# A change to a kernel

A Trainium2 kernel in raw Bass. Each change is traced through the code before it is run; then its result is given, and at the end why.

## The inputs

From the reference program:

~~~python
D_MODEL = 1024
BATCH = 1
SEQ = 512
DEPTH = 2
N_A_LAYERS = DEPTH // 2
N_B_LAYERS = DEPTH - N_A_LAYERS
GDN_HEADS = 8
GDN_DK = 128
GDN_DV = 128
GDN_QK_WIDTH = GDN_HEADS * GDN_DK
GDN_V_WIDTH = GDN_HEADS * GDN_DV
GDN_CONV = 4
GDN_CHUNK = 64
GDN_IN_WIDTH = 2 * GDN_QK_WIDTH + 2 * GDN_V_WIDTH + 2 * GDN_HEADS
FOX_HEADS = 16
FOX_HD = 64
FOX_WIDTH = FOX_HEADS * FOX_HD
FOX_QBLOCK = 128
KV_WIDTH = 2 * FOX_WIDTH + FOX_HEADS
D_FF = int(math.ceil(8 * D_MODEL / 3 / 256) * 256)
RMS_EPS = 1e-6
DEPTH_2 = 1
CHUNK = 64
ROPE_THETA = 10000.0
NEG_INF = -1e30
A_HEADS = 8
A_HEAD_DIM = 64
A_WIDTH = A_HEADS * A_HEAD_DIM
IDX_HEADS = 8
IDX_DIM = 64
IDX_ROPE_DIM = 32
TOPK_MAX = 256
SPARSE_Q_BLOCK = 32
B_HEADS = 8
B_NOPE_DIM = 64
B_ROPE_DIM = 32
B_QK_DIM = B_NOPE_DIM + B_ROPE_DIM
B_V_DIM = 64
B_WIDTH = B_HEADS * B_V_DIM
Q_LORA = 384
KV_LORA = 256
DENSE_Q_BLOCK = 128
D_MIX = A_WIDTH + B_WIDTH
_drawn_inputs = setup_inputs
def setup_inputs(seed=0):
    out = dict(first_inputs(seed))
    for name, value in second_inputs(seed + 1).items():
        if name != "x":
            out[name + "_2"] = value
    return out
def setup_inputs(seed=0):
    import zlib
    import numpy as np
    out = dict(_drawn_inputs(seed))
    spreads = {}
    factors = {'norm_gain_2': 8.0,
     'a_q_norm_2': 8.0,
     'a_k_norm_2': 8.0,
     'b_q_latent_norm_2': 8.0,
     'b_kv_latent_norm_2': 8.0,
     'w_uq_2': 2.952,
     'b_q_norm_2': 8.0,
     'b_k_norm_2': 8.0}
    for name, (base, spread) in spreads.items():
        noise = np.random.default_rng([zlib.crc32(name.encode()), seed]).standard_normal(out[name].shape)
        drawn = base * np.exp(spread * noise) if base else spread * noise
        out[name] = __import__('jax').numpy.asarray(drawn.astype(out[name].dtype))
    for name, factor in factors.items():
        out[name] = (out[name] * factor).astype(out[name].dtype)
    return out
~~~

## The kernel

This version passes the check below. Parts that the changes do not touch are left out, as marked.

~~~python
import math
from contextlib import ExitStack
import numpy as np
import concourse.bass as bass
from concourse import mybir
F32 = mybir.dt.float32
F32R = mybir.dt.float32r
ALU = mybir.AluOpType
ACT = mybir.ActivationFunctionType
AX_X = mybir.AxisListType.X
P = 128
D = 1024
# ... lines 13 to 28 left out
LEVELS = 6
STAGES = [("qkv", 12), ("z", 4), ("gout", 4), ("fin0", FT), ("fout0", FT // 2), ("fk", 4), ("fv", 4),
          ("fq", 4), ("fo", 4), ("fin1", FT), ("fout1", FT // 2), ("in2", 8), ("uq", 2), ("ukv", 1),
          ("in2b", 8), ("out2", 4)]
BASE = {}
NSLOT = 0
for _name, _count in STAGES:
    BASE[_name] = NSLOT
    NSLOT += _count
CONSTS = [("ident", 128), ("upto", 512), ("strict", 128), ("tril", 128), ("negcausal", 128), ("negchunk", 128),
# ... lines 39 to 44 left out
NMASK = LEVELS + 2
IN2_BLOCKS = [(2560, 3016), (3016, 3304), (2048, 2560), (0, 512), (512, 1024), (1024, 1536), (1536, 2048), (3304, 3816)]
KB = 1024
# ... lines 48 to 54 left out
AT_ARENA = 132 * KB
def program(nc, x_in, wpack, wba, wf, gains, convw, vecs, consts, masks, out):
    ctx = ExitStack()
    with ctx:
# ... lines 59 to 62 left out
        def sem(name):
            if name not in sems:
                sems[name] = ctx.enter_context(nc.semaphore(name))
            return sems[name]
# ... lines 67 to 77 left out
        PS = ctx.enter_context(nc.psum_tensor("PS", [P, 8, 512], F32))
        def const(name):
            a, n = CAT[name]
            return csb[:, a:a + n]
        ident = const("ident")
        ones = const("upto")[:, 128:256]
# ... lines 84 to 89 left out
        w_hi, w_lo, w_used = sem("w_hi"), sem("w_lo"), sem("w_used")
        w_loaded = [sem("w_loaded0"), sem("w_loaded1")]
        def act_split(n, static=None, i=0):
# ... lines 93 to 95 left out
            if q >= 2:
                act.wait_ge(w_used, q - 1 + 2 * i)
            act.activation(whi[q % 2][:, :], wraw[q % 2][:, :], ACT.Copy).then_inc(w_hi, 1)
# ... lines 99 to 109 left out
        class Norm:
# ... lines 111 to 139 left out
            def act_first(self):
# ... lines 141 to 149 left out
                nc.scalar.activation(wshi[:, :], wsraw[:, :], ACT.Copy).then_inc(sem("ws_hi"), 1)
# ... lines 151 to 174 left out
        class Turn:
# ... lines 176 to 189 left out
            def act_tile(self, t):
                for half in range(2):
                    nc.scalar.wait_ge(sem("turn_ps"), self.n0 + 2 * t + half + 1)
                    nc.scalar.activation(hT_hi[:, 4 * half:4 * half + 4, t * P:(t + 1) * P],
                                         PS[:, 2 * t + half, :].rearrange("p (k c) -> p k c", k=4),
                                         ACT.Copy).then_inc(sem("turn_hi"), 1)
# ... lines 196 to 214 left out
        class Mix:
            def __init__(self, nth, stage, nslots, g):
                self.n0, self.m0 = TT * nth, (TT - 1) * nth
                self.b, self.ns, self.g = BASE[stage], nslots, g
                self.ss, self.ms, self.rt, self.r = (stat(TT) for _ in range(4))
            def mix_ready(self, eng, t):
                if t < TT - 1:
                    eng.wait_ge(sem("mix_sum"), self.m0 + t + 1)
                else:
                    eng.wait_ge(w_used, self.b + self.ns)
            def pe_slot(self, n, first, final, lhi, llo, ready=None, tiles=range(TT)):
                q = n % 2
                for t in tiles:
# ... lines 228 to 242 left out
                    if t == tiles[-1] and TT - 1 in tiles:
                        last.then_inc(w_used, 1)
# ... lines 245 to 291 left out
        GOUT = Mix(0, "gout", 4, 1)
# ... lines 293 to 300 left out
        def feat_slot(q, wait_slot, rhs=None):
# ... lines 302 to 308 left out
            last.then_inc(w_used, 1)
        def feat_tile(n, t):
# ... lines 311 to 318 left out
            if t == TT - 2:
                last.then_inc(w_used, 1)
        def tok_slot(n, k0, nk, cols, bank0, first, final, hi=None, lo=None, tiles=range(TT)):
# ... lines 322 to 332 left out
            if tiles[-1] == TT - 1:
                last.then_inc(w_used, 1)
        qkvT = at("qkvT", AT_ARENA, [P, 3 * GH, SEQ])
        zs = at("zs", AT_ARENA + 48 * KB, [P, TT, D])
# ... lines 337 to 345 left out
        def pe_qkv_step(i):
            for p in range(2):
                nc.tensor.wait_ge(w_lo, BASE["qkv"] + p + 1 + 2 * i)
                nc.tensor.wait_ge(sem("qkv_raw"), 4 * i + 2 * p - 2)
                feat_slot(p, None)
        def act_qkv_step(i, first):
            for p in range(2):
                nc.scalar.wait_ge(w_used, BASE["qkv"] + p + 1 + 2 * i)
                for h in range(2):
                    if not first:
                        nc.scalar.wait_ge(sem("qkv_conv"), 4 * i + 2 * p + h - 3)
                    nc.scalar.activation(cvb[2 * p + h][:, 3:3 + SEQ], PS[:, 2 * p + h, :],
                                         ACT.Copy).then_inc(sem("qkv_raw"), 1)
                act_split(2 + 2 * i + p, 2 + p, i)
                for h in range(2):
                    nc.scalar.wait_ge(sem("qkv_conv"), 4 * i + 2 * p + h + 1)
                    nc.scalar.activation(qkvT[:, bass.ds(4 * i + 2 * p + h, 1), :].rearrange("p a b -> p (a b)"),
                                         cva[h][:, :], ACT.Silu).then_inc(sem("qkv_silu"), 1)
# ... lines 364 to 366 left out
                for h in range(2):
                    j = 4 * i + 2 * p + h
                    v.wait_ge(sem("qkv_raw"), j + 1)
                    if not (first and p == 0):
                        v.wait_ge(sem("qkv_silu"), j - 1)
                    src = cvb[2 * p + h]
                    v.tensor_scalar(cva[h][:, :], src[:, 0:SEQ], cw[:, 0, bass.ds(j, 1)], None,
                                    ALU.mult).then_inc(sem("qkv_tap"), 1)
                    for tap in range(1, 4):
                        v.wait_ge(sem("qkv_tap"), 3 * j + tap)
                        v.scalar_tensor_tensor(out=cva[h][:, :], in0=src[:, tap:tap + SEQ],
                                               scalar=cw[:, tap, bass.ds(j, 1)], in1=cva[h][:, :], op0=ALU.mult,
                                               op1=ALU.add).then_inc(sem("qkv_conv" if tap == 3 else "qkv_tap"), 1)
        logitT = at("logitT", AT_ARENA + 88 * KB, [16, SEQ])
        def small_product(which, bank, done):
            nc.tensor.wait_ge(sem("ws_lo"), 1)
            o = PS[0:16, bank, :]
            for k in range(KT):
                w = (slice(None), slice(which * P + k * 16, which * P + (k + 1) * 16))
                nc.tensor.matmul(o, wshi[w], hT_hi[:, k, :], start=(k == 0), stop=False)
                nc.tensor.matmul(o, wshi[w], hT_lo[:, k, :], start=False, stop=False)
                last = nc.tensor.matmul(o, wslo[w], hT_hi[:, k, :], start=False, stop=(k == KT - 1))
            last.then_inc(sem(done), 1)
        def turn_logits(bank, nth, c=0):
            nc.tensor.wait_ge(sem("logitT"), nth)
            for t in range(TT):
                last = nc.tensor.transpose(PS[:, bank, c + t * 16:c + (t + 1) * 16], logitT[:, t * P:(t + 1) * P], ident[0:16, 0:16])
            last.then_inc(sem("logits"), 1)
        sqb = [b[:, 0:SEQ] for b in cva] + [b[:, 0:SEQ] for b in cvb]
        pick = stat(31)
        def pe_sums(j0, j1):
            for j in range(j0, j1):
                nc.tensor.wait_ge(sem("qk_sq"), j + 1)
                nc.tensor.matmul(PS[0:16, 6, :], pick[:, 15 - j:31 - j], sqb[j % 6], start=(j == 0),
                                 stop=(j == 15)).then_inc(sem("qk_ss"), 1)
        def pe_z():
            b, t = BASE["z"], nc.tensor
            for m in range(2):
                t.wait_ge(w_lo, b + m + 1)
                tok_slot(b + m, 4 * m, 4, 512, 4, m == 0, m == 1)
            t.wait_ge(sem("qkv_raw"), 3 * GH)
            t.wait_ge(w_lo, b + 3)
            tok_slot(b + 2, 0, 4, 512, 0, True, False)
            t.wait_ge(sem("z_silu"), 1)
            t.wait_ge(sem("pick"), 1)
            small_product(0, 4, "ba_logits")
            t.wait_ge(w_lo, b + 4)
            for c in range(TT):
                tok_slot(b + 3, 4, 4, 512, 0, False, True, tiles=[c])
                if c == 0:
                    turn_logits(7, 1)
                if c < TT - 1:
                    pe_sums(4 * c, 4 * c + 4)
        def act_squares(j0, j1):
            a = nc.scalar
            for j in range(j0, j1):
                if j >= 6:
                    a.wait_ge(sem("qk_ss"), j - 5)
                a.activation(sqb[j % 6], qkvT[:, j, :], ACT.Square).then_inc(sem("qk_sq"), 1)
        def act_z():
            b, a = BASE["z"], nc.scalar
            act_split(b + 2)
            a.wait_ge(w_used, b + 2)
            a.activation(zs[:, :, 0:512], PS[:, 4:8, :], ACT.Silu).then_inc(sem("z_silu"), 1)
            act_split(b + 3)
            act_split(b + 4)
            a.wait_ge(sem("ba_logits"), 1)
            a.activation(logitT[:, :], PS[0:16, 4, :], ACT.Copy).then_inc(sem("logitT"), 1)
            a.wait_ge(sem("vec_in"), 32)
            a.activation(nea[:, :], alog, ACT.Exp).then_inc(gate_a, 1)
            a.wait_ge(sem("qkv_silu"), 3 * GH)
            act_squares(0, 6)
            a.wait_ge(sem("logits"), 1)
            a.activation(eb[:, :, :], gb[:, :, 0:8], ACT.Exp, scale=-1.0).then_inc(gate_a, 1)
            a.wait_ge(sem("gate_nab"), 1)
            a.activation(ee[:, :, :], nab[:, :, :], ACT.Exp).then_inc(gate_a, 1)
            a.wait_ge(gate_a, 3)
            a.activation(ln1[:, :, :], ee[:, :, :], ACT.Ln, bias=1.0).then_inc(gate_a, 1)
            act_squares(6, 16)
            a.wait_ge(sem("qk_ss"), 2 * GH)
# ... lines 447 to 453 stand in the diff
        def s32():
            return stat(TT * GH).rearrange("p (t h) -> p t h", t=TT)
        eb, eb1, beta, xa, xm, nab, ee, ln1, spl, g = (s32() for _ in range(10))
        nea = stat(GH)
        ex = stat(3 * 32)
        eG, eR, eL = (ex[:, 32 * i:32 * i + 32].rearrange("p (t h) -> p t h", t=TT) for i in range(3))
        n2s = stat(64)
        rqk_t = stat(64)
        rqk = stat(64)
        rqkv = rqk.rearrange("p (t j) -> p t j", t=TT)
        beG, rqeG, rqs = s32(), s32(), s32()
        gb = PS[:, 7, 0:64].rearrange("p (t j) -> p t j", t=TT)
        def bt(ap, shape):
            return ap.unsqueeze(len(ap.shape)).to_broadcast(shape)
        def rows(ap, n):
            return ap.unsqueeze(1).to_broadcast([P, n, ap.shape[1]])
        gate_a = sem("gate_a")
        def dve_gates():
            v = nc.vector
            v.wait_ge(gate_a, 2)
            v.tensor_scalar(eb1[:, :, :], eb[:, :, :], 1.0, None, ALU.add).then_inc(dve_step, 1)
            stepped()
            v.reciprocal(beta[:, :, :], eb1[:, :, :]).then_inc(dve_step, 1)
            v.tensor_tensor(xa[:, :, :], gb[:, :, 8:16], rows(dtb, TT), ALU.add).then_inc(dve_step, 1)
            stepped(2)
            v.tensor_scalar(xm[:, :, :], xa[:, :, :], 0.0, None, ALU.max).then_inc(dve_step, 1)
            stepped()
            v.scalar_tensor_tensor(out=nab[:, :, :], in0=xm[:, :, :], scalar=-2.0, in1=xa[:, :, :], op0=ALU.mult,
                                   op1=ALU.add).then_inc(sem("gate_nab"), 1)
            v.wait_ge(gate_a, 4)
            v.tensor_tensor(spl[:, :, :], xm[:, :, :], ln1[:, :, :], ALU.add).then_inc(dve_step, 1)
            stepped()
            v.scalar_tensor_tensor(out=g[:, :, :], in0=spl[:, :, :], scalar=-1.0, in1=rows(nea, TT), op0=ALU.mult,
                                   op1=ALU.mult).then_inc(sem("gate_g"), 1)
            v.wait_ge(sem("logits"), 2)
            v.tensor_scalar(n2s[:, :], PS[:, 7, 64:128], EPS, None, ALU.add).then_inc(sem("qk_ms"), 1)
            v.wait_ge(sem("qk_rt"), 1)
            v.reciprocal(rqk[:, :], rqk_t[:, :]).then_inc(dve_step, 1)
            stepped()
            v.tensor_scalar(rqs[:, :, :], rqkv[:, :, 0:8], GD ** -0.5, None, ALU.mult).then_inc(dve_step, 1)
            v.wait_ge(gate_a, 5)
            v.tensor_tensor(beG[:, :, :], beta[:, :, :], eG[:, :, :], ALU.mult).then_inc(dve_step, 1)
            stepped()
            v.tensor_tensor(rqeG[:, :, :], rqs[:, :, :], eG[:, :, :], ALU.mult).then_inc(dve_step, 1)
            stepped(2)
        def pe_gates():
            t = nc.tensor
            t.wait_ge(sem("gate_g"), 1)
            g2 = g.rearrange("p t h -> p (t h)")
            t.matmul(PS[:, 5, 0:32], const("upto")[:, 0:P], g2, start=True, stop=True)
            t.matmul(PS[:, 5, 32:64], const("strict"), g2, start=True, stop=True)
# ... lines 505 to 511 stand in the diff
        B["S"] = at("g_S", AT_GAIN, [P, GH, P])
        B["LT"] = [B["LT0"], B["LT1"]]
        msk = B["msk"]
        oss, oms, ort, orr = (stat(GH) for _ in range(4))
        def hs(hf):
            return slice(4 * hf, 4 * hf + 4)
        def bank(b):
            return PS[:, b, :].rearrange("p (h c) -> p h c", h=4)
        HB = [P, 4, P]
        def gw(eng, name, c, hf):
            eng.wait_ge(sem("g_" + name), 2 * c + hf + 1)
        def gl(eng, name, c, l, hf):
            eng.wait_ge(sem("g_" + name), 2 * (LEVELS * c + l - 1) + hf + 1)
        def gx(eng, name, c, l, hf):
            eng.wait_ge(sem("g_" + name), 2 * ((LEVELS - 1) * c + l - 1) + hf + 1)
        def g1(eng, name, c, hf):
            if c:
                eng.wait_ge(sem("g_" + name), 2 * (c - 1) + hf + 1)
        def group(name, b, hf, lhsT, rhs, transpose=False):
            for j in range(4):
                h = 4 * hf + j
                o = PS[:, b + hf, j * P:(j + 1) * P]
                if transpose:
                    last = nc.tensor.transpose(o, lhsT(h), ident)
                else:
                    last = nc.tensor.matmul(o, lhsT(h), rhs(h), start=True, stop=True)
            last.then_inc(sem("g_" + name), 1)
        def pe_chunk(c):
            t = nc.tensor
            ct = slice(c * P, (c + 1) * P)
            for hf in range(2):
                if c:
                    gw(t, "vn", c - 1, hf)
                    gl(t, "Pe", c - 1, LEVELS, hf)
                group("TK", 0, hf, lambda h: qkvT[:, GH + h, ct], None, True)
            for hf in range(2):
                if c:
                    g1(t, "oq", c - 1, hf)
                group("TV", 2, hf, lambda h: qkvT[:, 2 * GH + h, ct], None, True)
            for hf in range(2):
                gw(t, "mg", c, hf)
                if c:
                    gw(t, "o2", c - 1, hf)
                t.matmul(PS[:, 4 + hf, :], const("upto")[:, 0:P], B["mgP"][:, hs(hf), :], start=True,
                         stop=True).then_inc(sem("g_D"), 1)
            for hf in range(2):
                gw(t, "kn", c, hf)
                if c:
                    gw(t, "S", c - 1, hf)
                group("TKN", 6, hf, lambda h: B["kn"][:, h, :], None, True)
            for hf in range(2):
                gw(t, "knT", c, hf)
                group("KK", 0, hf, lambda h: B["knT"][:, h, :], lambda h: B["knT"][:, h, :])
                gw(t, "bv", c, hf)
                group("QK", 2, hf, lambda h: qkvT[:, h, ct], lambda h: B["knT"][:, h, :])
            for hf in range(2):
                gw(t, "A", c, hf)
                gw(t, "E", c, hf)
                group("TA", 4, hf, lambda h: B["A"][:, h, :], None, True)
                gw(t, "Aqk", c, hf)
                group("TQ", 6, hf, lambda h: B["Aqk"][:, h, :], None, True)
            for l in range(1, LEVELS + 1):
                for hf in range(2):
                    gl(t, "LT", c, l, hf)
                    if l == 1:
                        gw(t, "X0", c, hf)
                        gw(t, "XT0", c, hf)
                    else:
                        gx(t, "X", c, l - 1, hf)
                        gl(t, "XT", c, l - 1, hf)
                    group("Pm", 0, hf, lambda h: B["LT"][l % 2][:, h, :], lambda h: B["X"][:, h, :])
                for hf in range(2):
                    gl(t, "Pe", c, l, hf)
                    if l < LEVELS:
                        group("Xm", 2, hf, lambda h: B["XT"][:, h, :], lambda h: B["mgP"][:, h, :])
                    group("XTm", 4, hf, lambda h: B["mgP"][:, h, :], lambda h: B["XT"][:, h, :])
            if c:
                for hf in range(2):
                    gw(t, "AqkT", c, hf)
                    gw(t, "S", c - 1, hf)
                    group("KS", 6, hf, lambda h: B["knT"][:, h, :], lambda h: B["S"][:, h, :])
            for hf in range(2):
                g1(t, "r", c, hf)
                gl(t, "XT", c, LEVELS, hf)
                rhs = B["r"] if c else B["bv"]
                group("VN", 0, hf, lambda h: B["XT"][:, h, :], lambda h: rhs[:, h, :])
                if c:
                    group("QS", 2, hf, lambda h: qkvT[:, h, ct], lambda h: B["S"][:, h, :])
            for hf in range(2):
                gw(t, "vn", c, hf)
                gw(t, "AqkT", c, hf)
                group("O2", 4, hf, lambda h: B["AqkT"][:, h, :], lambda h: B["E"][:, h, :])
                if c < TT - 1:
                    gw(t, "kd", c, hf)
                    g1(t, "ks", c, hf)
                    group("SU", 6, hf, lambda h: B["kn"][:, h, :], lambda h: B["E"][:, h, :])
        def act_chunk(c):
            a = nc.scalar
            for hf in range(2):
                gw(a, "D", c, hf)
                if c:
                    gw(a, "SU", c - 1, hf)
                a.activation(B["E"][:, hs(hf), :], bank(4 + hf), ACT.Exp).then_inc(sem("g_E"), 1)
            for hf in range(2):
                gw(a, "TKN", c, hf)
                a.activation(B["knT"][:, hs(hf), :], bank(6 + hf), ACT.Copy).then_inc(sem("g_knT"), 1)
            for hf in range(2):
                gw(a, "TA", c, hf)
                if c:
                    gl(a, "LT", c - 1, LEVELS, hf)
                a.activation(B["AT"][:, hs(hf), :], bank(4 + hf), ACT.Copy).then_inc(sem("g_AT"), 1)
                gw(a, "TQ", c, hf)
# ... lines 624 to 629 stand in the diff
                    a.activation(B["mgP"][:, hs(hf), :], bank(hf), ACT.Copy).then_inc(sem("g_Pe"), 1)
                if c and l == 2:
                    act_root(c - 1)
            for hf in range(2):
                gw(a, "VN", c, hf)
                a.activation(B["E"][:, hs(hf), :], bank(hf), ACT.Copy).then_inc(sem("g_vn"), 1)
        def output(c):
            return qkvT[:, 0:GH, c * P:(c + 1) * P]
        def squared(c):
            return qkvT[:, GH:2 * GH, c * P:(c + 1) * P]
        def act_squared(c):
            a = nc.scalar
            g1(a, "o", c, 1) if c else gw(a, "o2", c, 1)
            a.activation(squared(c), output(c), ACT.Square).then_inc(sem("g_osq"), 1)
        def act_root(c):
            nc.scalar.wait_ge(sem("g_oms"), c + 1)
            nc.scalar.activation(ort[:, :], oms[:, :], ACT.Sqrt).then_inc(sem("g_ort"), 1)
        def dve_mean(c):
            v = nc.vector
            v.wait_ge(sem("g_osq"), c + 1)
            v.tensor_reduce(oss[:, :], squared(c), AX_X, ALU.add).then_inc(dve_step, 1)
            stepped()
            v.tensor_scalar(oms[:, :], oss[:, :], 1.0 / GD, EPS, ALU.mult, ALU.add).then_inc(sem("g_oms"), 1)
        def dve_gated(c):
            v = nc.vector
            v.wait_ge(sem("g_ort"), c + 1)
            v.reciprocal(orr[:, :], ort[:, :]).then_inc(dve_step, 1)
            stepped()
            v.tensor_tensor(output(c), output(c), bt(orr[:, :], [P, GH, P]), ALU.mult).then_inc(dve_step, 1)
            stepped()
# ... lines 660 to 676 stand in the diff
                                ALU.mult).then_inc(sem("g_M"), 1)
            for l in range(1, LEVELS + 1):
                for hf in range(2):
                    gw(p, "AT", c, hf)
                    if l > 2:
                        gl(p, "Pm", c, l - 2, hf)
                    p.tensor_tensor(B["LT"][l % 2][:, hs(hf), :], B["AT"][:, hs(hf), :], rows(msk[:, l + 1, :], 4),
                                    ALU.mult).then_inc(sem("g_LT"), 1)
                if l == 2:
                    for hf in range(2):
                        gw(p, "TKN", c, hf)
                        p.tensor_tensor(B["kn"][:, hs(hf), :], B["kn"][:, hs(hf), :], bt(eR[:, c, hs(hf)], HB),
                                        ALU.mult).then_inc(sem("g_kd"), 1)
            zc = zs[:, c, :].rearrange("p (h d) -> p h d", h=GH)
            p.wait_ge(sem("z_silu"), 2)
            p.tensor_tensor(zc, zc, rows(onorm, GH), ALU.mult).then_inc(sem("g_gz"), 1)
        def dve_chunk(c):
            v = nc.vector
            for hf in range(2):
                gw(v, "TK", c, hf)
                if c:
                    gw(v, "SU", c - 1, hf)
                v.tensor_tensor(B["kn"][:, hs(hf), :], bank(hf), bt(rqkv[:, c, 8 + 4 * hf:12 + 4 * hf], HB),
                                ALU.mult).then_inc(sem("g_kn"), 1)
            for hf in range(2):
                gw(v, "TV", c, hf)
                v.tensor_tensor(B["bv"][:, hs(hf), :], bank(2 + hf), bt(beta[:, c, hs(hf)], HB),
                                ALU.mult).then_inc(sem("g_bv"), 1)
            for hf in range(2):
                gw(v, "KK", c, hf)
                gw(v, "M", c, hf)
                v.tensor_tensor(B["A"][:, hs(hf), :], bank(hf), B["E"][:, hs(hf), :], ALU.mult).then_inc(dve_step, 1)
                stepped()
                v.tensor_tensor(B["A"][:, hs(hf), :], B["A"][:, hs(hf), :], bt(beta[:, c, hs(hf)], HB),
                                ALU.mult).then_inc(sem("g_A"), 1)
                gw(v, "QK", c, hf)
                v.tensor_tensor(B["Aqk"][:, hs(hf), :], bank(2 + hf), B["E"][:, hs(hf), :],
                                ALU.mult).then_inc(sem("g_Aqk"), 1)
            v.wait_ge(sem("msk_in"), 16)
            for hf in range(2):
                gw(v, "A", c, hf)
                v.tensor_tensor(B["X"][:, hs(hf), :], B["A"][:, hs(hf), :], rows(msk[:, 0, :], 4),
                                ALU.mult).then_inc(dve_step, 1)
                gw(v, "AT", c, hf)
                v.tensor_tensor(B["XT"][:, hs(hf), :], B["AT"][:, hs(hf), :], rows(msk[:, 1, :], 4),
                                ALU.mult).then_inc(dve_step, 1)
                stepped(2)
                v.tensor_tensor(B["X"][:, hs(hf), :], rows(ident, 4), B["X"][:, hs(hf), :],
                                ALU.subtract).then_inc(sem("g_X0"), 1)
                v.tensor_tensor(B["XT"][:, hs(hf), :], rows(ident, 4), B["XT"][:, hs(hf), :],
                                ALU.subtract).then_inc(sem("g_XT0"), 1)
                gw(v, "X0", c, hf)
                gw(v, "XT0", c, hf)
            for l in range(1, LEVELS + 1):
                for hf in range(2):
                    if l < LEVELS:
                        gx(v, "Xm", c, l, hf)
                        v.tensor_tensor(B["X"][:, hs(hf), :], B["X"][:, hs(hf), :], bank(2 + hf),
                                        ALU.subtract).then_inc(sem("g_X"), 1)
                    gl(v, "XTm", c, l, hf)
                    v.tensor_tensor(B["XT"][:, hs(hf), :], B["XT"][:, hs(hf), :], bank(4 + hf),
                                    ALU.subtract).then_inc(sem("g_XT"), 1)
                for hf in range(2):
                    if l < LEVELS:
                        gx(v, "X", c, l, hf)
                    gl(v, "XT", c, l, hf)
                if c and l == 1:
                    dve_mean(c - 1)
                if c and l == 3:
                    dve_gated(c - 1)
            for hf in range(2):
                if c:
                    g1(v, "KS", c, hf)
                    v.tensor_tensor(B["r"][:, hs(hf), :], bank(6 + hf), bt(beG[:, c, hs(hf)], HB),
                                    ALU.mult).then_inc(sem("g_ks"), 1)
                    g1(v, "ks", c, hf)
                    v.tensor_tensor(B["r"][:, hs(hf), :], B["bv"][:, hs(hf), :], B["r"][:, hs(hf), :],
                                    ALU.subtract).then_inc(sem("g_r"), 1)
            for hf in range(2):
                if c:
                    g1(v, "QS", c, hf)
                    v.tensor_tensor(B["A"][:, hs(hf), :], bank(2 + hf), bt(rqeG[:, c, hs(hf)], HB),
                                    ALU.mult).then_inc(sem("g_oq"), 1)
                gw(v, "O2", c, hf)
                v.tensor_tensor(output(c)[:, hs(hf), :], bank(4 + hf), bt(rqs[:, c, hs(hf)], HB),
                                ALU.mult).then_inc(sem("g_o2"), 1)
                gw(v, "o2", c, hf)
                if c:
                    g1(v, "oq", c, hf)
                    v.tensor_tensor(output(c)[:, hs(hf), :], output(c)[:, hs(hf), :], B["A"][:, hs(hf), :],
                                    ALU.add).then_inc(sem("g_o"), 1)
            if c < TT - 1:
                for hf in range(2):
                    gw(v, "SU", c, hf)
                    if c:
                        v.tensor_tensor(B["S"][:, hs(hf), :], B["S"][:, hs(hf), :], bt(eL[:, c, hs(hf)], HB),
                                        ALU.mult).then_inc(dve_step, 1)
                        stepped()
                        v.tensor_tensor(B["S"][:, hs(hf), :], B["S"][:, hs(hf), :], bank(6 + hf),
                                        ALU.add).then_inc(sem("g_S"), 1)
                    else:
                        v.tensor_copy(B["S"][:, hs(hf), :], bank(6 + hf)).then_inc(sem("g_S"), 1)
        GT = Turn(1, lambda t, k: zs[:, t, k * P:(k + 1) * P], lambda eng, t: eng.wait_ge(sem("g_og"), t + 1))
# ... lines 780 to 784 left out
        class Ffn:
            def __init__(self, l, norm, mix, after):
                self.norm, self.mix, self.next = norm, mix, after
                self.b, self.c = BASE[f"fin{l}"], BASE[f"fout{l}"]
# ... lines 789 to 817 left out
            def hi_of(self, static, i=0):
                if static >= 2:
                    nc.scalar.wait_ge(w_used, self.c + static - 1 + 2 * i)
# ... lines 821 to 824 left out
                nc.scalar.activation(ahi[static % 2][:, :, :], act_sb[:, bass.ds(2 * static + 4 * i, 2), :],
                                     ACT.Copy).then_inc(sem("ffn_hi"), 1)
            def act(self):
                a = nc.scalar
                def step(i, first, cut=False):
                    for p in range(2):
                        a.wait_ge(w_used, self.b + p + 1 + 2 * i)
                        if not first:
                            a.wait_ge(sem("ffn_prod"), self.p0 + 2 * i + p - 1)
                        a.activation(sil[p][:, :], PS[:, 2 * ((self.b + p) % 2), :], ACT.Silu).then_inc(sem("ffn_silu"), 1)
# ... lines 835 to 875 left out
        class Attention:
# ... lines 877 to 953 left out
            def copy_pt(self, e, u):
# ... lines 955 to 960 left out
                if e is nc.scalar:
                    nc.scalar.activation(o, i, ACT.Copy).then_inc(sem("at_pt"), 1)
                else:
                    nc.vector.tensor_copy(o, i).then_inc(sem("at_pt"), 1)
            def dve_out(self, g):
# ... lines 966 to 972 left out
                v.tensor_tensor(self.out(i, b), PS[:, self.obank(g), :].rearrange("p (a b c) -> p a b c", a=4, b=2),
                                bt(self.ri[:, c].rearrange("p (a b) -> p a b", a=4), [P, 4, 2, 64]),
# ... lines 975 to 1002 left out
        FOX = Attention([], FH, lambda h, i: QA[0:66, h, i * P:(i + 1) * P],
                        lambda h, a, b: KA[0:66, h, a * P:b * P].rearrange("p (j c) -> p j c", c=P), lambda h, j: FV[:, j, h * FD:(h + 1) * FD],
                        lambda i: (False, const("negcausal")),
# ... lines 1006 to 1008 left out
        def pe_heads(stage):
            b = BASE[stage]
# ... lines 1011 to 1016 left out
        def act_heads(stage, dst, scale):
            b = BASE[stage]
            for m in range(4):
                nc.scalar.wait_ge(w_used, b + m + 1)
                for r in range(2):
                    nc.scalar.activation(dst[0:64, 4 * m + r, :], PS[64 * r:64 * r + 64, 2 * ((b + m) % 2), :], ACT.Copy,
                                         scale=scale).then_inc(sem("heads_a"), 1)
                act_split(b + m + 2)
        def dve_heads(stage, dst, scale):
            b = BASE[stage]
            for m in range(4):
                nc.vector.wait_ge(w_used, b + m + 1)
# ... lines 1029 to 1035 left out
        def pe_foxproj():
            t = nc.tensor
            NKV.pe_head(BASE["fk"])
            pe_heads("fk")
            b = BASE["fv"]
# ... lines 1041 to 1050 left out
            def sum_gates():
                t.wait_ge(sem("lf"), 1)
                for j in range(TT):
                    last = t.matmul(PS[0:16, 5, j * P:SEQ], lf[:, j, :], const("upto")[:, 0:SEQ - j * P], start=(j == 0),
                                    stop=(j == TT - 1), skip_group_check=True)
                last.then_inc(sem("c_sum"), 1)
            NQ.pe_head(BASE["fq"], foxproj_free, sum_gates)
            pe_heads("fq")
        def act_foxproj():
            a = nc.scalar
            act_heads("fk", KA, 1.0)
            b = BASE["fv"]
            for cb in range(2):
                act_split(b + 2 * cb + 2)
                a.wait_ge(w_used, b + 2 * cb + 2)
                a.activation(FV[:, :, cb * 512:(cb + 1) * 512], PS[:, 4 - 4 * cb:8 - 4 * cb, :],
                             ACT.Copy).then_inc(sem("fv"), 1)
                act_split(b + 2 * cb + 3)
            a.wait_ge(sem("f_logits"), 1)
            a.activation(logitT[:, :], PS[0:16, 4, :], ACT.Copy).then_inc(sem("logitT"), 1)
# ... lines 1071 to 1077 left out
            a.activation(crow[0][:, :], PS[0:16, 5, :], ACT.Copy).then_inc(sem("c_rows"), 1)
            a.activation(crow[1][:, :], PS[0:16, 5, :], ACT.Copy, scale=-1.0).then_inc(sem("c_rows"), 1)
# ... lines 1080 to 1082 left out
        def dve_foxproj():
# ... lines 1084 to 1090 left out
            v.tensor_tensor(fl[:, :, :], PS[:, 6, 0:64].rearrange("p (t h) -> p t h", t=TT), rows(bfg, TT),
# ... lines 1092 to 1112 left out
        def pe_rows(mix, stage, turn):
            def slot(m, tiles):
                nc.tensor.wait_ge(w_lo, BASE[stage] + m + 1)
                mix.pe_slot(BASE[stage] + m, m == 0, m == 3, lambda kk, tt: hT_hi[:, 2 * m + kk, tt * P:(tt + 1) * P],
# ... lines 1117 to 1121 left out
        def act_rows(mix, stage, norm):
            for m in range(2):
                act_split(BASE[stage] + m + 2)
            act_chain(mix, norm, BASE[stage] + 5)
# ... lines 1126 to 1130 left out
        SLOT_OF = {n: (BASE["in2"] if j < 4 else BASE["in2b"] - 8) + 2 * j for j, n in enumerate(BLK)}
# ... lines 1132 to 1163 left out
        def pe_step(name):
# ... lines 1165 to 1177 left out
            elif name in ("uq0", "uq1"):
                n = BASE["uq"] + int(name[2])
# ... lines 1180 to 1182 left out
            elif name in ("ukv0", "ukv1"):
                half, q = int(name[3]), BASE["ukv"] % 2
                prep_done(t, "lckv")
                t.wait_ge(w_lo, BASE["ukv"] + 1)
# ... lines 1187 to 1194 left out
                last.then_inc(w_used if half else sem("kv_half"), 1)
# ... lines 1196 to 1217 left out
        def act_step(name):
            a, g = nc.scalar, group_of(name)
            bank4 = PS[:, g:g + 4, :]
            def evac(o, i, func=ACT.Copy, scale=1.0):
                a.activation(o, i, func, scale=scale).then_inc(sem("st_evac"), 1)
            if name in BLK:
# ... lines 1224 to 1229 left out
                if name in ("ga", "gb"):
                    c = 512 * (name == "gb")
                    evac(gz[:, :, c:c + 512], i, ACT.Silu)
# ... lines 1233 to 1236 left out
            elif name in ("uq0", "uq1"):
                n, q = BASE["uq"] + int(name[2]), int(name[2])
                act_split(n + 2)
                evac(qb[:, :, 4 * q:4 * q + 4, 0:BQ], PS[:, g:g + 4, 0:384].rearrange("p t (h c) -> p t h c", h=4))
            elif name in ("ukv0", "ukv1"):
                q = int(name[3])
                if q:
                    act_split(BASE["ukv"] + 2)
# ... lines 1245 to 1287 left out
        def dve_rope(x, half, table, tmp, last):
# ... lines 1289 to 1292 left out
            cos, sin = (const(s + table).rearrange("p (t c) -> p t c", t=TT).unsqueeze(2).to_broadcast(shape)
# ... lines 1294 to 1396 left out
        def mask_a(i):
            return (True, topm[i - 1][:, 0:(i + 1) * P]) if i else (False, const("negchunk"))
# ... lines 1399 to 1408 left out
        MLA = Attention([FOX], BH, lambda h, i: qb[0:BQ, i, h, :], lambda h, a, b: kb[0:BQ, a:b, h, :],
                        lambda h, j: vb[:, j, h, :], lambda i: (False, const("negchunk")), out_view, pbuf, ptbuf,
# ... lines 1411 to 1438 left out
        def act_second():
# ... lines 1440 to 1450 left out
            for n in range(2):
                act_split(BASE["out2"] + 2 + n)
# ... lines 1453 to 1467 left out
        def sp_second(load):
# ... lines 1469 to 1474 left out
            load(BASE["in2"] + 2, NSLOT)
# ... lines 1476 to 1481 left out
        def _(t):
            t.wait_ge(sem("const_in"), 16)
            N0.pe_head(BASE["qkv"])
# ... lines 1485 to 1487 left out
            pe_gates()
            for c in range(TT):
                pe_chunk(c)
            t.wait_ge(sem("g_o2"), 2 * TT)
            GT.pe()
            pe_rows(GOUT, "gout", GT)
            F0.pe()
            pe_foxproj()
            pe_fox()
            pe_rows(FO, "fo", FT_)
            F1.pe()
            pe_second()
        @block.scalar
        def _(a):
            N0.act_first()
            act_qkv_step(0, True)
            with a.Fori(1, 6) as i:
                act_qkv_step(i, False)
            act_z()
            for c in range(TT):
                act_chunk(c)
            act_squared(TT - 1)
            GT.act_tile(0)
            act_root(TT - 1)
            for t in range(1, TT):
                GT.act_tile(t)
            act_rows(GOUT, "gout", NF0)
            F0.act()
            act_foxproj()
            FOX.act()
            FT_.act()
            act_rows(FO, "fo", NF1)
            F1.act()
            act_second()
        @block.vector
        def _(v):
            for i in range(4):
                v.memset(cvb[i][:, 0:3], 0.0).then_inc(dve_step, 1)
            v.memset(pick[:, :], 0.0).then_inc(dve_step, 1)
            stepped(5)
            v.memset(pick[:, 15:16], 1.0).then_inc(sem("pick"), 1)
            N0.dve()
            v.wait_ge(sem("vec_in"), 32)
            dve_qkv_step(0, True)
            with v.Fori(1, 6) as i:
                dve_qkv_step(i, False)
            dve_gates()
            for c in range(TT):
                dve_chunk(c)
            dve_mean(TT - 1)
            GT.dve(0)
            dve_gated(TT - 1)
            for t in range(1, TT):
                GT.dve(t)
            dve_chain(GOUT, NF0)
            F0.dve()
            dve_foxproj()
            FOX.dve()
            for t in range(TT):
                FT_.dve(t)
            dve_chain(FO, NF1)
            F1.dve()
            dve_second()
        def pool_low(n0, n1):
            p = nc.gpsimd
            def low(n, q):
                p.wait_ge(w_hi, n + 1)
                p.tensor_tensor(wlo[q][:, :], wraw[q][:, :], whi[q][:, :].bitcast(F32),
                                ALU.subtract).then_inc(w_lo, 1)
            if n0 % 2:
                low(n0, 1)
                n0 += 1
            if n1 - n0 >= 2:
                with p.Fori(0, (n1 - n0) // 2) as i:
                    low(n0 + 2 * i, 0)
                    low(n0 + 2 * i + 1, 1)
            if (n1 - n0) % 2:
                low(n1 - 1, 0)
        @block.gpsimd
        def _(p):
# ... lines 1568 to 1574 stand in the diff
        @block.sync
        def _(s):
            def load(n0, n1):
                def one(n, q, i=0):
                    if n >= 2:
                        s.wait_ge(w_lo, n - 1 + 2 * i)
                    s.dma_start(wraw[q][:, :], wpack[bass.ds(n + 2 * i, 1), :, :].rearrange("a p c -> (a p) c")).then_inc(w_loaded[q], 16)
                if n0 < 2:
                    one(0, 0)
                    one(1, 1)
                    n0 = 2
                if n0 % 2:
                    one(n0, 1)
                    n0 += 1
                if n1 - n0 >= 2:
                    with s.Fori(0, (n1 - n0) // 2) as i:
                        one(n0, 0, i)
                        one(n0 + 1, 1, i)
                if (n1 - n0) % 2:
                    one(n1 - 1, 0)
            def load_x(t):
                s.dma_start(x_sb[:, t, :], x_in[0, t * P:(t + 1) * P, :]).then_inc(sem(f"x_in{t}"), 16)
            load_x(0)
            gain_load(0, None)
            s.dma_start(csb[:, :], consts).then_inc(sem("const_in"), 16)
            load_x(1)
            s.dma_start(wraw[0][:, :], wpack[0]).then_inc(w_loaded[0], 16)
            s.dma_start(wraw[1][:, :], wpack[1]).then_inc(w_loaded[1], 16)
            load_x(2)
            load_x(3)
            s.dma_start(wsraw[:, 0:P], wba).then_inc(sem("ws_in"), 16)
            s.dma_start(wsraw[:, P:2 * P], wf).then_inc(sem("ws_in"), 16)
            s.dma_start(cw, convw).then_inc(sem("vec_in"), 16)
            s.dma_start(vc[:, :], vecs[0:1, 0:160].partition_broadcast(P)).then_inc(sem("vec_in"), 16)
            gain_load(1, None)
            load(2, BASE["gout"] + 2)
            s.wait_ge(sem("qk_ss"), 2 * GH)
            s.dma_start(msk[:, :, :], masks).then_inc(sem("msk_in"), 16)
            load(BASE["gout"] + 2, BASE["gout"] + 4)
            gain_load(2, lambda e: e.wait_ge(sem("g_og"), TT))
            load(BASE["gout"] + 4, BASE["fout0"])
            gain_load(3, lambda e: GOUT.x_ready(e, TT - 1))
            load(BASE["fout0"], BASE["fk"] + 2)
            gain_load(4, lambda e: NF0.T.done(e))
            gain_load(5, lambda e: FOUT0.x_ready(e, TT - 1))
            load(BASE["fk"] + 2, BASE["fo"])
            s.wait_ge(sem("c_rows"), 2)
            s.wait_ge(sem("rows1"), 2)
            s.dma_start(KA[64:65, :, :], crow[1][:, :]).then_inc(sem("crows_in"), 16)
            s.dma_start(QA[65:66, :, :], crow[0][:, :]).then_inc(sem("crows_in"), 16)
            load(BASE["fo"], BASE["fo"] + 4)
            gain_load(6, lambda e: NKV.T.done(e))
            gain_load(7, lambda e: NQ.T.done(e))
            load(BASE["fo"] + 4, BASE["fout1"])
            gain_load(8, lambda e: FO.x_ready(e, TT - 1))
            gain_load(9, lambda e: NF1.T.done(e))
            load(BASE["fout1"], BASE["in2"] + 2)
            sp_second(load)
def constants():
    i = np.arange(P)
    row, col = i[:, None], i[None, :]
    f = np.float32
    upto = np.ones((P, SEQ), f)
    upto[:, :P] = row <= col
    parts = {"ident": row == col, "upto": upto, "strict": row > col, "tril": row >= col,
             "negcausal": np.where(row >= col, 0.0, NEG), "negchunk": np.where((row // 64) >= (col // 64), 0.0, NEG)}
    pos = np.arange(SEQ).astype(f)
    for name, d in (("a", 64), ("b", 32)):
        freqs = np.power(f(10000.0), -np.arange(d // 2, dtype=f) * f(2.0) / f(d)).astype(f)
        ang = (pos[:, None] * freqs[None, :]).astype(f).reshape(TT, P, d // 2).transpose(1, 0, 2).reshape(P, -1)
        parts["cos" + name], parts["sin" + name] = np.cos(ang), np.sin(ang)
    table = np.concatenate([np.asarray(parts[n], f) for n, _ in CONSTS], axis=1)
    masks = []
    for l in range(LEVELS + 1):
        s = 1 << l
        m = ((row // (2 * s)) == (col // (2 * s))) & ((row // s) % 2 == 1) & ((col // s) % 2 == 0)
        if l == 0:
            masks.append(m)
        masks.append(m.T)
    return np.ascontiguousarray(table), np.ascontiguousarray(np.stack(masks, 1).astype(f))
# ... lines 1655 to 1717 left out
~~~

## The check

Each version is built for the chip and then run in the instruction-level simulator with its race detector on. The run must end, and the outputs must be finite and agree with the reference within bounds. A version can fail by a data race, a semaphore race, a deadlock, NaN or inf, wrong values, a read of memory that it has not written, or a refusal by the build. The simulator fills memory that was never written with NaN and refuses most reads of bytes that still belong to an earlier tile.

## Change 1, to the kernel above

~~~diff
--- before.py
+++ after.py
@@ -447,7 +447,7 @@
             a.activation(logitT[:, :], PS[0:16, 6, :], ACT.Copy).then_inc(sem("logitT"), 1)
             a.wait_ge(sem("gate_cum"), 1)
             a.activation(ex[:, :], PS[:, 5, 0:96], ACT.Exp).then_inc(gate_a, 1)
-            a.activation(zs[:, :, 512:1024], PS[:, 0:4, :], ACT.Silu).then_inc(sem("z_silu"), 1)
+            a.activation(zs[:, :, 512:1024], PS[:, 0:4, :], ACT.Copy).then_inc(sem("z_raw"), 1)
             a.wait_ge(sem("qk_ms"), 1)
             a.activation(rqk_t[:, :], n2s[:, :], ACT.Sqrt).then_inc(sem("qk_rt"), 1)
             act_split(b + 5)
@@ -505,7 +505,7 @@
             t.matmul(PS[:, 5, 64:96], ones, g2, start=True, stop=True).then_inc(sem("gate_cum"), 1)
             pe_sums(12, 16)
             turn_logits(7, 2, 64)
-            t.wait_ge(sem("z_silu"), 2)
+            t.wait_ge(sem("z_raw"), 1)
         SC = [AT_HHI + 4 * KB * i for i in range(8)] + [AT_XN, AT_XN + 4 * KB, AT_JUNK] + [LATE + 4 * KB * i for i in range(4)]
         names = ["kn", "bv", "mgP", "E", "A", "Aqk", "AT", "AqkT", "LT0", "LT1", "knT", "X", "XT", "r", "msk"]
         B = {n: at("g_" + n, SC[i], [P, GH, P]) for i, n in enumerate(names)}
@@ -624,6 +624,9 @@
                 a.activation(B["AqkT"][:, hs(hf), :], bank(6 + hf), ACT.Copy).then_inc(sem("g_AqkT"), 1)
             if c:
                 act_squared(c - 1)
+            else:
+                a.wait_ge(sem("z_raw"), 1)
+                a.activation(zs[:, :, 512:1024], zs[:, :, 512:1024], ACT.Silu).then_inc(sem("z_silu"), 1)
             for l in range(1, LEVELS + 1):
                 for hf in range(2):
                     gl(a, "Pm", c, l, hf)
@@ -660,17 +663,22 @@
             v.wait_ge(sem("g_gz"), c + 1)
             zc = zs[:, c, :].rearrange("p (h d) -> p h d", h=GH)
             v.tensor_tensor(zc, zc, output(c), ALU.mult).then_inc(sem("g_og"), 1)
+        def pool_decays(c):
+            p = nc.gpsimd
+            if c == 0:
+                p.wait_ge(sem("gate_g"), 1)
+            for hf in range(2):
+                if c:
+                    gl(p, "XTm", c - 1, LEVELS, hf)
+                p.tensor_tensor(B["mgP"][:, hs(hf), :], bt(g[:, c, hs(hf)], HB), rows(const("strict"), 4),
+                                ALU.mult).then_inc(sem("g_mg"), 1)
         def pool_chunk(c):
             p = nc.gpsimd
             if c == 0:
                 p.wait_ge(sem("msk_in"), 16)
-                p.wait_ge(sem("gate_g"), 1)
                 p.wait_ge(gate_a, 5)
-            for hf in range(2):
-                if c:
-                    gl(p, "XTm", c - 1, LEVELS, hf)
-                p.tensor_tensor(B["mgP"][:, hs(hf), :], bt(g[:, c, hs(hf)], HB), rows(const("strict"), 4),
-                                ALU.mult).then_inc(sem("g_mg"), 1)
+            else:
+                pool_decays(c)
             for hf in range(2):
                 gw(p, "E", c, hf)
                 p.tensor_tensor(B["E"][:, hs(hf), :], B["E"][:, hs(hf), :], rows(const("tril"), 4),
@@ -1568,7 +1576,9 @@
             pool_low(0, 2)
             p.wait_ge(sem("ws_hi"), 1)
             p.tensor_tensor(wslo[:, :], wsraw[:, :], wshi[:, :].bitcast(F32), ALU.subtract).then_inc(sem("ws_lo"), 1)
-            pool_low(2, BASE["gout"] + 2)
+            pool_low(2, BASE["gout"] + 1)
+            pool_decays(0)
+            pool_low(BASE["gout"] + 1, BASE["gout"] + 2)
             for c in range(TT):
                 pool_chunk(c)
             pool_low(BASE["gout"] + 2, NSLOT)
~~~

### Trace

1. Hunks in order.
 - act_z: the second-half evacuation of banks 0-3 into `zs[:, :, 512:1024]` becomes a Copy, and its increment becomes `z_raw` instead of `z_silu`.
 - pe_gates: the closing wait becomes `z_raw` >= 1.
 - act_chunk: for c = 0 an in-place Silu over `zs[:, :, 512:1024]` is added, after `z_raw` >= 1, incrementing `z_silu`.
 - pool_decays: the `mgP` writes and the `gate_g` wait move out of pool_chunk; pool_chunk keeps `msk_in` and `gate_a` 5 for c = 0.
 - gpsimd body: `pool_low(2, BASE["gout"] + 2)` is cut into `pool_low(2, BASE["gout"] + 1)`, `pool_decays(0)`, `pool_low(BASE["gout"] + 1, BASE["gout"] + 2)`.

2. Evacuation and `z_raw`. Does the PE still leave banks 0-3 alone until they are copied out? The Copy reads `PS[:, 0:4, :]` and its own completion increments `z_raw`. pe_gates waits `t.wait_ge(sem("z_raw"), 1)` before pe_chunk(0) writes banks 0 and 1. `z_raw` has one increment in the printed lines, so the wait has one source. This is closed by that wait.

3. In-place Silu. It reads what ScalarE wrote earlier; `a.wait_ge(sem("z_raw"), 1)` stands before it, so the read follows completion. `z_silu` goes 1 (first half, act_z) and then 2. The Pool reader waits `p.wait_ge(sem("z_silu"), 2)` before `tensor_tensor(zc, zc, rows(onorm, GH))`, so the Pool multiply sees Silu output in both halves. The only printed wait on value 1 is in pe_z, satisfied by the first Silu. No circular wait appears: before the new Silu ACT needs `TA` and `TQ` of chunk 0, and the PE needs Pool's `g_M` through the DVE's `g_A`; Pool's `z_silu` wait is at the end of pool_chunk(0), after those increments.

4. Slot numbers of the split. STAGES gives BASE qkv = 0, z = 12, gout = 16. `pool_low(2, 17)`: n0 is even, 15 slots, seven loop trips for slots 2..15, then `low(16, 0)`. The later `pool_low(17, 18)` takes `low(17, 1)`. The buffers q = n % 2 are right, and `w_lo` still rises to 18 in order.

5. Can Pool hang at `gate_g`? DVE raises it after `gate_a` 4, which is ACT's ln1. ACT gets there after `act_split(b + 4)` = slot 16, `ba_logits`, `logits` 1 and `gate_nab`. Slot 16's load needs `w_lo` 15, which Pool reaches before decays. The PE's slot 15 needs `w_lo` 16, also reached earlier. Nothing on that path needs slot 17's low part, so there is no deadlock.

6. Waits formerly ahead of the first `mgP` write. The old order was low(17), then `msk_in` 16, `gate_g` 1, `gate_a` 5. low(17) waits `w_hi` 18, which is ACT's `act_split(b + 5)`. By the printed rule `act.wait_ge(w_used, q - 1 + 2 * i)`, called with a slot number, a split of slot 17 follows `w_used` 16, hence slot 15's last matmul. `msk_in` also followed `s.wait_ge(sem("qk_ss"), 2 * GH)`. Now only low(16) and `gate_g` stand ahead: low(16) gives `w_used` 15, that is slot 14, and `gate_g` gives `logits` 1.

7. What bytes does `mgP` hold? `SC = [AT_HHI + 4 * KB * i for i in range(8)]`, with "mgP" at index 2: AT_HHI + 8 KB to AT_HHI + 12 KB, 8 x 128 x 4 bytes. The allocation of `hT_hi` is not printed; the name AT_HHI and the eight 4 KB pieces match the 16 KB `hT_hi` and another 16 KB for its low part. The indexing `hT_hi[:, 4 * half:4 * half + 4, t * P:(t + 1) * P]` gives [P, 8, 512] with 2 KB per k, so `mgP` covers k = 4 and 5, all tokens.

8. Who still reads k = 4 and 5? pe_z's last slot: `tok_slot(b + 3, 4, 4, 512, 0, False, True, tiles=[c])` for c = 0..3, with k0 = 4 and nk = 4. The body of tok_slot is left out, but its arguments name k 4..7 and token tile c of the normalised input. `turn_logits(7, 1)` runs only after tile 0. So `logits` 1, and through it `gate_g`, orders tile 0 before Pool but says nothing about tiles 1, 2 and 3.

9. Does another edge hold Pool back until tile 3? ACT's sequence is act_squares(0, 6), `logits` 1, Exp, Exp, Ln (`gate_a` 4), then act_squares(6, 16). DVE turns `gate_a` 4 into `gate_g` in two operations, without any `qk_ss` wait. PE order is tile 0, turn, sums 0-3, tile 1, sums 4-7, tile 2, sums 8-11, tile 3. Sums 6 and 7 need squares issued after Ln. So tiles 2 and 3 come after `gate_a` 4, while Pool is released shortly after that same event. Tile 3 further needs squares 8..11, each held by `qk_ss`. Nothing makes Pool wait for it, nor makes tiles 2 and 3 wait for Pool.

10. Consequence. The Pool write of `mgP` and the PE reads of the k = 4, 5 operand are unordered. The Trainium skill's architecture page says engines run in parallel and are ordered only by semaphores. Tile 3 would probably read decay values instead of activations, so wrong values would follow, but the unordered overlap is met first.

11. Remaining places. For c >= 1 pool_decays keeps `gl(p, "XTm", c - 1, LEVELS, hf)`, so later trips are unchanged. `eR` is still guarded by `gate_a` 5 in pool_chunk(0), and the masks by `msk_in`. The moved operands `g` and "strict" are in SBUF, legal for Pool; `g` is ordered by `gate_g`.

12. Weighing. The Copy/Silu split closes by its waits. The early `mgP` write loses the edge through slot 17 and `qk_ss` that kept it behind the last z slot. The layout of `hT_hi` is inferred from names and sizes, which is the main doubt. The forecast is a data race between Pool's write of `mgP` and PE's reads in tiles 1 to 3 of slot 15.

Verdict before the run: it fails with a data race (chance of passing: 6 in 100).

### Result

The version failed with a data race.

~~~text
RaceCondition: Single-core race (core 0)
WRITE(g_mgP_80) without proper synchronization with prior op READ(hT_hi_57) which is PE instruction #894, but this WRITE is only synchronized with PE instructions through #888.
Prior Instruction I-702 :  PE Matmult out=[dt.float32@PS_set+512:[[4096, 128], [1, 512]]] in=[dt.float32r@wlo1_55_set:[[2048, 128], [1, 512]], dt.float32r@hT_hi_57_set+2176:[[4096, 128], [1, 128]]] start_tensor_calc=False stop_tensor_calc=False tile_size=(128, 128) tile_position=(0, 0) 
Current Instruction I-12108 :  PL TensorTensor wait:S[gate_g]>=1 out=[dt.float32@g_mgP_80_set:[[1024, 128], [1, 512]]] in=[dt.float32@small_64_set+719:[[2048, 128], [1, 4], [0, 128]], dt.float32@csb_56_set+640:[[1536, 128], [0, 4], [1, 128]]] op=AluOpType.mult  update:S[g_mg]++1
~~~

## Trying a fix

Steps 8 and 9 found this fault. PE #894 reads `hT_hi` at +2176, k = 4, token tile 1; `gate_g` orders Pool's `g_mgP` write only through PE #888. Pool needs the completion of slot 15: `w_used` at 16, waited for inside `pool_decays(0)`.

~~~diff
--- before.py
+++ after.py
@@ -667,4 +667,5 @@
             p = nc.gpsimd
             if c == 0:
+                p.wait_ge(w_used, BASE["z"] + 4)
                 p.wait_ge(sem("gate_g"), 1)
             for hf in range(2):
~~~

The sixteenth `w_used` increment sits on the last matmul of slot 15's tile 3, after every PE read of the z inputs. Slot 15 needs `w_lo` 16 and ACT squares, none of which needs the decays, so no cycle appears. The decays stay ahead of slot 17. The early `g_mg` no longer implies `gate_a` 5, but `z_raw` still follows ACT's bank 5 read. Left-out readers of `z_silu` are the small remaining risk. Chance of passing: 90 in 100.

The patched version passed the check.

The run confirms that waiting for `w_used` 16 orders Pool's first decays behind slot 15. It does not show values on a chip, where the patched version was not run. The patch cures the fault. It gives up the overlap of these decays with the later tiles of slot 15, while they stay ahead of slot 17's low part. No other printed place needs the wait: for c >= 1, `XTm` already guards the write.

## Why change 1 failed

What decides the case is that engines are ordered only by semaphores, as the Trainium skill's architecture page says, and `logits` 1 is raised after tile 0. Before the change `gate_a` 5 protected the bytes too: ACT waits for `qk_ss` 16 before it, and the PE's last sums follow tile 3. A chip would likely be harmed: decays could replace activations there (not run).

The trace in hindsight. The forecast was right. Steps 7 to 9 decided it, and they hold. Step 7 inferred the placement of `hT_hi` from names and sizes, and step 8 the body of `tok_slot` from its arguments; the message settles both as far as needed. Step 6 rested partly on the left-out body of `act_split`. The patched version passed with the Copy/Silu split left in place, which agrees with steps 2 and 3. Step 10's wrong values were not seen, since the check stopped at the race.

To carry over. When a producer is moved earlier past waits, check which of those waits also ordered it behind the last reader of the bytes that its destination reuses, including a reader split into tiles around the event that releases it.
